# A change to a kernel

A Trainium2 kernel in raw Bass. Each change is traced through the code before it is run; then its result is given, and at the end why.

## The inputs

From the reference program:

~~~python
D_MODEL = 1024
BATCH = 1
SEQ = 512
DEPTH = 2
EPS = 1e-6
NEG_INF = -1e30
FORCED_SCORE = 1e9
NSA_HEADS = 8
NSA_KV_GROUPS = 2
NSA_HEAD_DIM = 64
CMP_BLOCK = 32
CMP_STRIDE = 16
CMP_HIDDEN = 256
SEL_BLOCK = 64
SEL_TOP_N = 16
WINDOW = 512
NSA_Q_BLOCK = 64
MLA_HEADS = 8
MLA_Q_RANK = 256
MLA_KV_RANK = 128
MLA_NOPE_DIM = 64
MLA_ROPE_DIM = 32
MLA_V_DIM = 64
ROPE_THETA = 10000.0
ATTN_Q_BLOCK = 128
REL_BUCKETS = 32
REL_MAX_DIST = 128
CONV_WIDTH = 3
D_FF = 2816
N_EXPERTS = 8
TOP_K = 2
D_FF_EXPERT = 1408
MOE_ROW_BLOCK = 256
NSA_Q_W = NSA_HEADS * NSA_HEAD_DIM
NSA_KV_W = NSA_KV_GROUPS * NSA_HEAD_DIM
NSA_GATE_W = NSA_HEADS * 3
EVEN_IN_SIZES = (NSA_Q_W,) + (NSA_KV_W,) * 6 + (NSA_GATE_W, MLA_Q_RANK, MLA_KV_RANK, MLA_ROPE_DIM)
EVEN_IN_W = sum(EVEN_IN_SIZES)
MIX_OUT_W = NSA_HEADS * NSA_HEAD_DIM + MLA_HEADS * MLA_V_DIM
DEPTH_2 = 1
CHUNK = 64
D_MIX = D_MODEL
LRU_WIDTH = D_MIX // 4
LRU_HEADS = 4
LRU_HEAD_DIM = LRU_WIDTH // LRU_HEADS
CONV_WIDTH_2 = 4
def setup_inputs(seed=0):
    out = dict(first_inputs(seed))
    for name, value in second_inputs(seed + 1).items():
        if name != "x":
            out[name + "_2"] = value
    return out
def setup_inputs(seed=0):
    import zlib
    import numpy as np
    out = dict(_drawn_inputs(seed))
    spreads = {}
    factors = {'nsa_q_norm': 6.854,
     'nsa_k_norm': 3.498,
     'mla_cq_norm': 3.376,
     'mla_ckv_norm': 3.224,
     'mla_q_norm': 4.216,
     'mla_k_norm': 4.639,
     'moe_b_router': 2.858,
     'norm1_g_2': 3.114,
     'lru_ba_2': 64.0,
     'lru_bx_2': 22.343,
     'lru_norm_g_2': 15.873,
     'fox_qnorm_g_2': 7.646,
     'fox_knorm_g_2': 7.891,
     'fox_norm_g_2': 14.781,
     'rwkv_w2_2': 8.0,
     'rwkv_a0_2': 5.802,
     'rwkv_kk_2': 145.45,
     'rwkv_ka_2': 6.065,
     'rwkv_ln_g_2': 33.444,
     'rwkv_ln_b_2': 35.089,
     'norm2_g_2': 3.843,
     'router_gb_2': 36.051,
     'router_eb_2': 37.465,
     'conv_b_2': 2.739}
    for name, (base, spread) in spreads.items():
        noise = np.random.default_rng([zlib.crc32(name.encode()), seed]).standard_normal(out[name].shape)
        drawn = base * np.exp(spread * noise) if base else spread * noise
        out[name] = jnp.asarray(drawn.astype(out[name].dtype))
    for name, factor in factors.items():
        out[name] = (out[name] * factor).astype(out[name].dtype)
    return out
~~~

## The kernel

This version passes the check below. Parts that the changes do not touch are left out, as marked.

~~~python
import math
from contextlib import ExitStack, contextmanager
import numpy as np
import concourse.bass as bass
from concourse import mybir
F32 = mybir.dt.float32
F32R = mybir.dt.float32r
ALU = mybir.AluOpType
ACT = mybir.ActivationFunctionType
AX = mybir.AxisListType
P = 128
SEQ, DM = 512, 1024
NT = SEQ // P
# ... lines 14 to 23 left out
class Steps:
    def __init__(self, eng, sem):
        self.eng, self.sem, self.n = eng, sem, 0
# ... lines 27 to 32 left out
def norm_transpose(nc, C, x, gain, xnT, xs, name, loads=None, gain_loaded=None):
# ... lines 34 to 78 left out
        rows = mem.enter_context(nc.sbuf_tensor(name + "_rows", [P, SEQ], F32))
# ... lines 80 to 120 left out
            nc.vector.tensor_copy(rows[0:n, :], PS[0:n, 0, :]).then_inc(s["copied"], 1)
# ... lines 122 to 141 left out
def products(nc, C, name, jobs, ready=None, chained=False, loads=None):
# ... lines 143 to 169 left out
def norm_features(nc, C, name, groups, eps=EPS):
    B = 4
    G = len(groups)
    batches = [range(a, min(a + B, G)) for a in range(0, G, B)]
    with ExitStack() as mem, stage(nc, name, "squared summed logged rstd steps normed") as (block, s):
        sq = mem.enter_context(nc.sbuf_tensor(name + "_sq", [P, 4, SEQ], F32))
        rs = mem.enter_context(nc.sbuf_tensor(name + "_rs", [P, 2 * B, SEQ], F32))
        tt = mem.enter_context(nc.sbuf_tensor(name + "_tt", [P, 2, SEQ], F32))
        ec = mem.enter_context(nc.sbuf_tensor(name + "_eps", [P, 1], F32))
# ... lines 179 to 182 left out
        def part(ap):
# ... lines 184 to 195 left out
                    nc.gpsimd.tensor_tensor(sq[rows, m % 4, 0:n], src, src, ALU.mult).then_inc(s["squared"], 1)
# ... lines 197 to 224 left out
        def _(dve):
# ... lines 226 to 240 left out
            for a in range(0, G, 2):
# ... lines 242 to 244 left out
                for g in gs:
                    rows, n = part(groups[g]["src"][0])
                    for src, gain, dst in zip(groups[g]["src"], groups[g]["gain"], groups[g]["dst"]):
                        nc.vector.scalar_tensor_tensor(out=dst, in0=src, scalar=gain, in1=rs[rows, g % (2 * B), 0:n],
                                                       op0=ALU.mult, op1=ALU.mult).then_inc(s["normed"], 1)
                dve.wait_ge(s["normed"], first[gs[-1] + 1])
def attention(nc, C, name, jobs, loads=None, beside=None):
# ... lines 252 to 254 left out
    with ExitStack() as mem, stage(
            nc, name, "scored biased maxed exped inv coef scaled turned placed valued stored " + (beside.sems if beside else "")) as (block, s):
# ... lines 257 to 262 left out
        for m in range(pairs):
            stores.append(stores[-1] + (1 if jobs[2 * m]["stop"] else 0))
        if loads is not None:
            @block.sync
            def _(sp):
                loads(sp, s) if beside else loads(sp)
        if beside:
            @block.gpsimd
            def _(pool):
                beside.pool(pool, s)
        @block.tensor
# ... lines 274 to 281 stand in the diff
                ins = nc.tensor.matmul(PS[:, u % 3, 0:(i + 1) * P], q[:, i * P:(i + 1) * P], k[:, 0:(i + 1) * P],
                                       start=True, stop=job["extra"] is None)
                if job["extra"] is not None:
                    ins = nc.tensor.matmul(PS[:, u % 3, 0:(i + 1) * P], job["extra"][0], job["extra"][1][:, 0:(i + 1) * P],
                                           start=False, stop=True)
                ins.then_inc(s["scored"], 1)
            def turn(u):
# ... lines 289 to 292 left out
                for kb in range(i + 1):
# ... lines 294 to 304 left out
                        nc.tensor.matmul(PS[job["rows"], bank, :], job["first"][0], job["first"][1], start=True, stop=False)
                for kb in range(NT):
                    for n, job in enumerate(both):
                        ins = nc.tensor.matmul(PS[job["rows"], bank, kb * P:SEQ], job["v"](kb), pT[:, (2 * m + n) % 4, kb, kb * P:SEQ],
                                               start=kb == 0 and start and job["first"] is None, stop=kb == NT - 1 and stop)
# ... lines 310 to 362 left out
        def _(dve):
# ... lines 364 to 399 left out
            done = 0
# ... lines 401 to 466 left out
def split_features(nc, C, name, xnT, xL, xH, jobs, plain=(), chained=False, loads=None, wH=None):
    RH = 2
    NP = len(plain)
    with ExitStack() as mem, stage(nc, name, "made taken steps x_high x_split high split") as (block, s):
# ... lines 471 to 513 left out
        def _(dve):
            steps = Steps(dve, s["steps"])
            def low(j):
# ... lines 517 to 538 left out
def gated_parts(nc, C, name, xnT, x, parts, F, wg, wu, wd):
    NF = F // P
    ND = 2 * NF
    UR, DR = 4, NF
    last_user = {c % UR: c for c in range(NF)}
    uses = [len(range(r, NF, UR)) for r in range(UR)]
    sems = ("xh xl up_high up_split up_free down_high down_split down_free made u_made silu hidden h_high h_split y_made y_taken "
            + " ".join(f"up{r}" for r in range(UR)) + " " + " ".join(f"down{r}" for r in range(DR)))
    with ExitStack() as mem, stage(nc, name, sems) as (block, s):
        def sb(n, shape, dt=F32R):
            return mem.enter_context(nc.sbuf_tensor(name + n, shape, dt))
# ... lines 550 to 554 left out
        upH, downH, hH, xH = sb("_upH", [P, UR, 2, KD, P]), sb("_downH", [P, DR, 512]), sb("_hH", [P, NF, SEQ]), sb("_xH", [P, KD, SEQ])
# ... lines 556 to 639 left out
        def _(dve):
# ... lines 641 to 645 left out
            with dve.Fori(0, parts) as e:
                def low(tile, whole, high, need, done):
# ... lines 648 to 680 left out
def plan_tiles(nc, mem, name, NC):
    return [mem.enter_context(nc.sbuf_tensor(name + n, shape, dt)) for n, shape, dt in
            (("_table", [P, 17], I32), ("_dests", [P, NC, NT], U32), ("_ids", [P, NT], U32))]
def plan_passes(nc, C, name, tiles, hits, NE, CAP, loads):
    Q = 16
    NC = len(hits)
    table, dests, ids = tiles
    def sb(n, shape, m):
        return m.enter_context(nc.sbuf_tensor(name + n, shape, F32))
    with ExitStack() as m2, stage(nc, name, "zeroed masked counted steps") as (block, s):
        before, mask = sb("_before", [P, P], m2), sb("_mask", [P, NT, NE], m2)
        cnt, t, le, qi = sb("_cnt", [P, NE], m2), sb("_t", [P, 4, NE], m2), sb("_le", [P, Q, NE], m2), sb("_qi", [P, Q], m2)
        tf, place, own, at = sb("_tf", [P, Q], m2), sb("_place", [P, NT, NE], m2), sb("_own", [P, NC, NT, NE], m2), sb("_at", [P, NC, NT], m2)
# ... lines 694 to 749 left out
class ExpertWeights:
    def __init__(self, nc, mem, name, F, wg, wu, wd, NW):
        self.NF, self.NW, self.HK = F // P, NW, KD // 2
        self.chunks = [(f, min(512, F - f)) for f in range(0, F, 512)]
        self.wg, self.wu, self.wd = wg, wu, wd
        self.items = [(m, c, half) for c in range(len(self.chunks)) for m in ("gate", "up") for half in range(2)]
        self.items += [("down", i, min(2, self.NF - i)) for i in range(0, self.NF, 2)]
        self.R, self.AHEAD, self.CUT = 6, 2, 2 if NW else 1
        assert len(self.items) % self.R == 0
        self.w = mem.enter_context(nc.sbuf_tensor(name + "_w", [P, self.R, self.HK * 512], F32))
        self.loaded = [nc.alloc_semaphore(f"{name}_loaded{r}") for r in range(self.R)]
# ... lines 761 to 765 left out
    def columns(self, tile, i, ring, kk):
        flat = tile[:, i % ring, 0:self.size(i)]
# ... lines 768 to 770 left out
    def load(self, sp, e, i):
        kind, c, n = self.items[i]
        flat, come = self.w[:, i % self.R, 0:self.size(i)], self.loaded[i % self.R]
# ... lines 774 to 783 left out
        for j in range(2):
            to = flat[:, j * self.size(i) // 2:(j + 1) * self.size(i) // 2]
# ... lines 786 to 789 left out
def sorted_passes(nc, C, name, x, xnT, ring, table, dests, ids, Q, NE, F, NW, OVER, weight):
# ... lines 791 to 799 left out
    NC = len(chunks)
    part = F // NW if NW else F
    pieces = [[(max(f, j * part), min(f + n, (j + 1) * part), j) for j in range(max(NW, 1)) if max(f, j * part) < min(f + n, (j + 1) * part)]
              for f, n in chunks]
    NI, S = len(items), 3 if OVER else 4
    after = lambda offset, last=NI - 1: {min(4 * c + offset, last): c for c in range(NC)}
# ... lines 806 to 814 left out
    sems = ("issued sorted idx_come x_come xg_high xg_low xg_over gathered gathered_over high split used free silu hid hid_over "
            "turned turned_over hT_high hT_done hTo_done o_act o_dve o_free stored cw steps " + " ".join(f"got{t}" for t in range(NT)))
    with ExitStack() as mem, stage(nc, name, sems) as (block, s):
        def sb(n, shape, dt=F32R):
            return mem.enter_context(nc.sbuf_tensor(name + n, shape, dt))
# ... lines 820 to 906 left out
        def _(pe):
# ... lines 908 to 923 left out
            with pe.Fori(0, n) as q:
# ... lines 925 to 969 left out
                for i, (kind, c, n_rows) in enumerate(items[4 * NC:], 4 * NC):
# ... lines 971 to 974 left out
                    for r in range(n_rows):
                        row = c + r
# ... lines 977 to 1053 left out
        def _(dve):
            def low(q, i):
# ... lines 1056 to 1136 left out
    C = Consts()
    C.PS = mem.enter_context(nc.psum_tensor("PS", [P, 8, 512], F32))
    C.ident = mem.enter_context(nc.sbuf_tensor("ident", [P, P], F32))
    C.ones = mem.enter_context(nc.sbuf_tensor("ones", [P, P], F32))
    C.ones64 = mem.enter_context(nc.sbuf_tensor("ones64", [P, P], F32))
    C.causal = mem.enter_context(nc.sbuf_tensor("causal", [P, P], F32))
    C.one = mem.enter_context(nc.sbuf_tensor("one", [P, 1], F32))
# ... lines 1144 to 1160 left out
NH, HD = 8, 64
# ... lines 1162 to 1179 left out
    half = ROT // 2
# ... lines 1181 to 1187 left out
def mixer_even(nc, C, D, x, xnT):
    with ExitStack() as mem:
        def sb(name, shape, m=mem):
            return m.enter_context(nc.sbuf_tensor("ev_" + name, shape, F32))
        yT = sb("yT", [P, 8, SEQ])
# ... lines 1193 to 1208 left out
        loaded = {n: nc.alloc_semaphore("ev_loaded_" + n) for n in "gx small x tables scratch bias zero w0 w1 w2 w3 w4 cmp mla rope".split()}
        pieces = [(Q0, KC0), (KC0, KS0), (KS0, KW0), (KW0, CQ0), (CQ0, EV_W)]
        with ExitStack() as memB:
# ... lines 1212 to 1217 left out
            with ExitStack() as memW:
                W = sb("W", [P, KD, EV_W], memW)
                WL = low_alias(nc, "ev_W_low", [P, KD, EV_W])
                win = D["ev_w_in"][0].rearrange("(p k) n -> p k n", k=KD)
                small = 0
# ... lines 1223 to 1236 left out
                def load_rest(sp):
                    nonlocal small
                    smalls = [(gcq[:, :], D["mla_cq_norm"][0].rearrange("(k p) -> p k", p=P)),
# ... lines 1240 to 1249 left out
                    small = 16 * len(smalls)
# ... lines 1251 to 1445 left out
        qz = xnT
# ... lines 1447 to 1470 left out
        jobs = []
# ... lines 1472 to 1534 left out
def mixer_odd(nc, C, D, x, xnT):
    TAPS = 3
    with ExitStack() as mem:
        def sb(name, shape, m=mem):
            return m.enter_context(nc.sbuf_tensor("od_" + name, shape, F32))
        yT = sb("yT", [P, 8, SEQ])
        yL = low_alias(nc, "od_yT_low", [P, 8, SEQ])
        gx, taps = sb("gx", [P, KD]), sb("taps", [P, TAPS, 8])
        memW = mem.enter_context(ExitStack())
        cg, cu, conv = sb("cg", [P, SEQ], memW), sb("cu", [P, 2, SEQ + TAPS - 1], memW), sb("conv", [P, 2, SEQ], memW)
        W = sb("W", [P, KD, 3 * DM], memW)
        WL = low_alias(nc, "od_W_low", [P, KD, 3 * DM])
        xH = memW.enter_context(nc.sbuf_tensor("od_xH", [P, KD, SEQ], F32R))
        loaded = {n: nc.alloc_semaphore("od_loaded_" + n) for n in "gx small w0 w1 w2 w3".split()}
        win = D["od_w_in"][0].rearrange("(p k) (s n) -> p k s n", k=KD, s=3)
# ... lines 1550 to 1583 left out
        jobs = []
# ... lines 1585 to 1602 left out
def make_index(nc, name, mem, n):
    index, low = (mem.enter_context(nc.sbuf_tensor(name + s, [P, NT, n], F32)) for s in ("_index", "_low"))
# ... lines 1605 to 1612 left out
def two_of(nc, C, name, mem, scores, n, picked=None):
    def sb(s, shape):
        return mem.enter_context(nc.sbuf_tensor(name + s, shape, F32))
    index, low = make_index(nc, name + "_index", mem, n)
# ... lines 1617 to 1636 left out
def moe_top2(nc, C, D, x, xnT):
    NE, F = D["moe_w_gate"].shape[1], D["moe_w_gate"].shape[3]
# ... lines 1639 to 1641 left out
    with ExitStack() as mem:
        def sb(name, shape, m=mem):
            return m.enter_context(nc.sbuf_tensor("moe_" + name, shape, F32))
        loaded, kept = nc.alloc_semaphore("moe_loaded"), nc.alloc_semaphore("moe_kept")
# ... lines 1646 to 1648 left out
        with ExitStack() as front:
# ... lines 1650 to 1659 left out
            Q = plan_passes(nc, C, "moe_plan", tiles, [one, two], NE, P + 32, lambda sp: sp.wait_ge(kept, 16 * NT))
# ... lines 1661 to 1663 left out
def ffn(nc, C, D, x, xnT):
    with ExitStack() as mem:
        gx = mem.enter_context(nc.sbuf_tensor("ffn_gx", [P, KD], F32))
# ... lines 1667 to 1675 left out
        F = D["ffn_w_gate"].shape[2] // parts
# ... lines 1677 to 1679 left out
def moe_groups(nc, C, D, x, xnT):
    NE, F = D["exp_w_gate_2"].shape[1], D["exp_w_gate_2"].shape[3]
    NG = D["router_gw_2"].shape[2]
# ... lines 1683 to 1685 left out
    with ExitStack() as mem:
        def sb(name, shape, m=mem):
            return m.enter_context(nc.sbuf_tensor("hm_" + name, shape, F32))
        loaded, kept = nc.alloc_semaphore("hm_loaded"), nc.alloc_semaphore("hm_kept")
        ring = ExpertWeights(nc, mem, "hm_pass", PG * F, lambda e, c: gv[e, c], lambda e, c: uv[e, c], lambda e: dv[e], PG)
        tiles = plan_tiles(nc, mem, "hm_plan", 1)
        with ExitStack() as front:
# ... lines 1693 to 1701 left out
            index, low = make_index(nc, "hm_index", front, NG)
# ... lines 1703 to 1736 left out
            Q = plan_passes(nc, C, "hm_plan", tiles, [group], NG, P, weights_kept)
# ... lines 1738 to 1740 left out
LW, FW, RW = 256, 512, 256
XA0, GA0, FQ0, FK0, FV0, FL0, PC0, IN_W = 0, 256, 512, 1024, 1536, 2048, 2056, 2952
CHUNK = 64
SUB = 16
def wkv_masks():
    r, c = np.arange(P)[:, None], np.arange(P)[None, :]
    same = lambda n: (r // n) == (c // n)
    return np.stack([same(SUB) & (r > c), same(SUB) & (r < c), same(2 * SUB) & ~same(SUB) & (r > c),
# ... lines 1749 to 1758 stand in the diff
    XG, FQ, FK, PA, PB = 1, 2, 3, 4, 5
    piece_of = [XG] * 4 + [FQ] * 4 + [FK] * 4 + [PA] * 4 + [PB] * 3
    last_job = {p: NV + max(j for j in range(NJ) if piece_of[j] == p) for p in (XG, FQ, FK)}
    GATE, NORM = 4, 4
    sems = ("made taken x_high x_split high split steps act lam soft conv gated sigm la curve gap root lru squared summed logged rstd newton normed "
            "shifted mixed bent copied decayed placed begun")
    with ExitStack() as mem, stage(nc, "s_in", sems) as (block, s):
        def sb(n, shape, dt=F32):
            return mem.enter_context(nc.sbuf_tensor("s_in_" + n, shape, dt))
# ... lines 1768 to 1774 stand in the diff
                return PA + ORDER[j - 12] // 4, ORDER[j - 12] % 4 * P
            return piece_of[j], (j - piece_of.index(piece_of[j])) * P
        def weights(j):
            p, a = columns(j)
            return W[:, p % 2, :, a:a + P]
        def weights_low(j):
            p, a = columns(j)
            return WL[:, p % 2, :, a:a + P]
        normal = [(fq, i, cols["fqg"]) for i in range(4)] + [(fk, i, cols["fkg"]) for i in range(4)]
        @block.sync
        def _(sp):
            for dst, src in smalls:
                sp.dma_start(dst, src, allow_slow_non_contiguous=True).then_inc(loaded["small"], 16)
            for p, need in ((FQ, NT), (FK, last_job[XG] + 1), (PA, last_job[FQ] + 1), (PB, last_job[FK] + 1)):
                a, b = pieces[p]
                sp.wait_ge(s["made"], need)
                sp.dma_start(W[:, p % 2, :, 0:b - a], win[:, :, a:b]).then_inc(loaded[f"w{p}"], 16)
                if p == FK:
                    sp.wait_ge(s["squared"], 1)
                    sp.wait_ge(s["decayed"], 1)
                    for m in range(4):
                        sp.dma_start(fk_even[HD:HD + 1, m], decay[2 * m:2 * m + 1]).then_inc(s["placed"], 16)
            sp.wait_ge(s["copied"], 4)
            for m in range(4):
                sp.dma_start(fk[0:1, m], decay[2 * m + 1:2 * m + 2]).then_inc(s["placed"], 16)
            sp.wait_ge(s["placed"], 128)
        @block.tensor
        def _(pe):
            def feature(j):
                n = NV + j
                pe.wait_ge(s["split"], j + 1)
                pe.wait_ge(s["taken"], n - NF + 1)
# ... lines 1807 to 1846 left out
        def _(act):
# ... lines 1848 to 1852 left out
            def roots(first, n, N):
                for g in range(first, first + n):
                    act.wait_ge(s["summed"], g + 1)
                    if g >= 4:
                        act.wait_ge(s["normed"], g - 3)
                    nc.scalar.activation(rs[:, g % 4], PS[:, NORM + g % 4, :], ACT.Ln, bias=ec[:, 0:1], scale=1.0 / N).then_inc(s["logged"], 1)
                for g in range(first, first + n):
                    act.wait_ge(s["logged"], g + 1)
                    nc.scalar.activation(rs[:, g % 4], rs[:, g % 4], ACT.Exp, scale=-0.5).then_inc(s["rstd"], 1)
            step = Steps(act, s["act"])
            for k in range(KD):
                nc.scalar.activation(xH[:, k], xnT[:, k], ACT.Copy).then_inc(s["x_high"], 1)
            for j in range(NJ):
                high(j)
                if j == 3:
# ... lines 1868 to 1871 left out
                    nc.scalar.activation(fl[:, :], fl[:, :], ACT.Ln, bias=C.one[0:8, 0:1]).then_inc(s["soft"], 1)
# ... lines 1873 to 1876 left out
                if j == 7:
                    act.wait_ge(s["la"], 2)
                    nc.scalar.activation(flat(h[:, :, :]), flat(la[:, :, :]), ACT.Tanh).then_inc(s["curve"], 1)
                    act.wait_ge(s["curve"], 1)
                    nc.scalar.activation(flat(la[:, :, :]), flat(la[:, :, :]), ACT.Exp).then_inc(s["curve"], 1)
                if j == 8:
                    act.wait_ge(s["gap"], 1)
                    nc.scalar.activation(flat(h[:, :, :]), flat(h[:, :, :]), ACT.Sqrt).then_inc(s["root"], 1)
                    nc.scalar.activation(flat(ga[:, :, :]), flat(ga[:, :, :]), ACT.Gelu_apprx_tanh).then_inc(s["root"], 1)
                if j == 11:
# ... lines 1887 to 1903 stand in the diff
                pool.wait_ge(s["taken"], NV + 4 + g + 1)
# ... lines 1905 to 1929 stand in the diff
            def low(j):
                dve.wait_ge(s["high"], j + 1)
                nc.vector.tensor_tensor(weights_low(j), weights(j), f32(wH[:, j % RH]), ALU.subtract).then_inc(s["split"], 1)
            def x_low(k):
                dve.wait_ge(s["x_high"], k + 1)
                nc.vector.tensor_tensor(xL[:, k], xnT[:, k], f32(xH[:, k]), ALU.subtract).then_inc(s["x_split"], 1)
            def newton(gs, N):
                for g in gs:
                    dve.wait_ge(s["rstd"], g + 1)
                    step.n += 1
                    nc.vector.scalar_tensor_tensor(out=tt[:, g % 2], in0=PS[:, NORM + g % 4, :], scalar=N * EPS, in1=rs[:, g % 4],
                                                   op0=ALU.add, op1=ALU.mult).then_inc(s["steps"], 1)
                dve.wait_ge(s["steps"], step.n)
                for g in gs:
                    step.n += 1
                    nc.vector.scalar_tensor_tensor(out=tt[:, g % 2], in0=tt[:, g % 2], scalar=-0.5 / N, in1=rs[:, g % 4],
                                                   op0=ALU.mult, op1=ALU.mult).then_inc(s["steps"], 1)
                dve.wait_ge(s["steps"], step.n)
                for g in gs:
                    nc.vector.scalar_tensor_tensor(out=rs[:, g % 4], in0=tt[:, g % 2], scalar=1.5, in1=rs[:, g % 4],
                                                   op0=ALU.add, op1=ALU.mult).then_inc(s["newton"], 1)
                dve.wait_ge(s["newton"], gs[-1] + 1)
            def normed(gs):
# ... lines 1953 to 1960 stand in the diff
                for k in range(1, 4):
                    ins = nc.vector.scalar_tensor_tensor(out=xc[:, i], in0=xa[:, i, k:k + SEQ], scalar=taps[:, k, i:i + 1],
                                                         in1=xc[:, i], op0=ALU.mult, op1=ALU.add)
                    if k < 3:
                        step(ins)
# ... lines 1966 to 1971 stand in the diff
            for t in range(NT):
                dve.wait_ge(s["made"], t + 1)
                nc.vector.tensor_copy(fv[:, t], PS[:, t, :]).then_inc(s["taken"], 1)
            dve.wait_ge(s["made"], NV)
            nc.vector.tensor_copy(fl[:, :], PS[0:8, 0, :]).then_inc(s["taken"], 1)
            for k in range(2):
                x_low(k)
            low(0)
            for k in range(2, KD):
                x_low(k)
            low(1)
            for j in range(NJ):
# ... lines 1984 to 1987 left out
                nc.vector.tensor_copy(features[j], PS[:, n % NF, :]).then_inc(s["taken"], 1)
                if j == 0:
                    dve.wait_ge(loaded["small"], small)
                    dve.wait_ge(s["taken"], n + 1)
# ... lines 1992 to 1994 left out
                    nc.vector.scalar_tensor_tensor(out=lc[:, 1], in0=lc[:, 0], scalar=-2.0, in1=cols["lam"][:, :], op0=ALU.mult,
                                                   op1=ALU.subtract).then_inc(s["lam"], 1)
                    step(nc.vector.tensor_scalar(lf[:, :], fl[:, :], -1.0, 0.0, ALU.mult, ALU.max))
                    nc.vector.scalar_tensor_tensor(out=fl[:, :], in0=lf[:, :], scalar=-2.0, in1=fl[:, :], op0=ALU.mult,
                                                   op1=ALU.subtract).then_inc(s["lam"], 1)
                    conv(0)
                if j == 1:
                    dve.wait_ge(s["taken"], n + 1)
# ... lines 2003 to 2027 left out
                if j == 7:
                    dve.wait_ge(s["root"], 2)
                    for half in range(2):
                        nc.vector.tensor_tensor(ga[:, half], xc[:, half], ga[:, half], ALU.mult).then_inc(s["lru"], 1)
# ... lines 2032 to 2042 left out
def mixer_second(nc, C, D, x, xnT):
    with ExitStack() as mem:
        def sb(name, shape, m=mem):
            return m.enter_context(nc.sbuf_tensor("s_" + name, shape, F32))
        yT = sb("yT", [P, 8, SEQ])
        yL = low_alias(nc, "s_yT_low", [P, 8, SEQ])
        pm = sb("pm", [P, 7, SEQ + 1])
        cols = {}
        for n, w in (("gx", KD), ("lng", 2), ("cb", 2), ("ba", 2), ("bx", 2), ("lam", 2), ("fqg", 1), ("fkg", 1), ("fng", 4),
                     ("mu", 7), ("w0", 2), ("a0", 2), ("kk", 2), ("ka", 2), ("rk", 2), ("rlg", 2), ("rlb", 2), ("fb", 1)):
            cols[n] = sb(n, [P, w])
        taps = sb("taps", [P, 4, 2])
        wa, wx = sb("wa", [P, 2, P]), sb("wx", [P, 2, P])
        low = sb("low", [P, 3, RW])
        loaded = {n: nc.alloc_semaphore("s_loaded_" + n) for n in "gx small wfl w0 w1 w2 w3 w4 w5 wkv".split()}
# ... lines 2058 to 2064 stand in the diff
        smalls += [(cols["fkg"][a:a + HD, :], column(D["fox_knorm_g_2"][0])) for a in (0, HD)]
        smalls += [(cols["fb"][0:8, :], column(D["fox_fb_2"][0])), (cols["lam"][:, :], tiles("lru_lambda_2")), (cols["cb"][:, :], tiles("conv_b_2"))]
        smalls += [(taps[:, i], D["conv_w_2"][0, i].rearrange("(j p) -> p j", p=P)) for i in range(4)]
        for a in (0, HD):
            for i in range(2):
                smalls += [(wa[a:a + HD, i, a:a + HD], D["lru_wa_2"][0, 2 * i + a // HD]),
                           (wx[a:a + HD, i, a:a + HD], D["lru_wx_2"][0, 2 * i + a // HD])]
        smalls += [(cols[c][:, :], tiles(n)) for c, n in (
            ("ba", "lru_ba_2"), ("bx", "lru_bx_2"), ("lng", "lru_norm_g_2"), ("fng", "fox_norm_g_2"), ("mu", "rwkv_mu_2"),
            ("w0", "rwkv_w0_2"), ("a0", "rwkv_a0_2"), ("kk", "rwkv_kk_2"), ("ka", "rwkv_ka_2"), ("rlg", "rwkv_ln_g_2"), ("rlb", "rwkv_ln_b_2"))]
        smalls += [(cols["rk"][:, :], D["rwkv_rk_2"][0].rearrange("(i a) d -> (a d) i", a=2))]
        smalls += [(low[0:32, 0], D["rwkv_w2_2"][0]), (low[32:64, 1], D["rwkv_a2_2"][0]), (low[64:128, 2], D["rwkv_g2_2"][0])]
        small = 16 * len(smalls)
        with ExitStack() as memW:
            xa, ga, fl = sb("xa", [P, 2, SEQ + 3], memW), sb("ga", [P, 2, SEQ], memW), sb("fl", [8, SEQ], memW)
            wfl, W = sb("wfl", [P, KD, 8], memW), sb("W", [P, 2, KD, 512], memW)
            WL = low_alias(nc, "s_W_low", [P, 2, KD, 512])
            with stage(nc, "s_load", "x") as (block, s):
# ... lines 2083 to 2086 left out
                def _(dve):
                    nc.vector.memset(wa[:, :, :], 0.0)
                    nc.vector.memset(wx[:, :, :], 0.0)
                    nc.vector.memset(xa[:, :, 0:3], 0.0)
                    nc.vector.memset(pm[:, :, 0:1], 0.0)
            def first_pieces(sp):
                for i in (0, 1):
                    a, b = pieces[i]
                    sp.dma_start(W[:, i], win[:, :, a:b]).then_inc(loaded[f"w{i}"], 16)
                    if i == 0:
                        sp.dma_start(wfl[:, :, :], win[:, :, FL0:FL0 + 8]).then_inc(loaded["wfl"], 16)
# ... lines 2098 to 2117 stand in the diff
        spare = [t[:, :, :].rearrange("p t (h c) -> p t h c", h=4) for t in (fq, fk, fk_even, fv)]
        rwkv(nc, C, D, yT, xnT, pm, cols, prep, spare, At, Bt, Kt, Rt, al, gl, bonus, eLx, enL, eL, masks)
        memF.close()
        wout = sb("wout", [P, 8, DM])
        woutL = low_alias(nc, "s_wout_low", [P, 8, DM])
        add_projection(nc, C, "s_out", yT, yL, wout, woutL, x, D["w_out_2"][0].rearrange("(k p) n -> p k n", p=P))
        nc.clear_and_free_semaphores(list(loaded.values()))
        nc.all_engine_barrier(sem_only=True)
def paired(nc, C, name, jobs, first=None):
    with stage(nc, name, "made taken steps") as (block, s):
        PS = C.PS
        @block.tensor
        def _(pe):
            for n, (after, items, take) in enumerate(jobs):
                need = max(after, n - 3)
                if need > 0:
                    pe.wait_ge(s["taken"], need)
# ... lines 2135 to 2141 left out
        @block.vector
        def _(dve):
            steps = Steps(dve, s["steps"])
            if first is not None:
                first(dve, steps)
            for n, (after, items, take) in enumerate(jobs):
                dve.wait_ge(s["made"], n + 1)
# ... lines 2149 to 2158 stand in the diff
    def flat(self, tile):
        return tile[:, :, :].rearrange("p a b -> p (a b)")
    def sync(self, sp, s, masks, D):
        sp.dma_start(masks[:, :, :], D["wkv_masks"].rearrange("m p c -> p m c")).then_inc(self.loaded, 16)
        sp.dma_start(self.restart[:, :], D["chunk_restart"]).then_inc(self.loaded, 16)
    def pool(self, pool, s):
        g, p, flat = self.nc.gpsimd, self.p, self.flat
# ... lines 2166 to 2189 stand in the diff
        done(g.tensor_tensor(self.al[:, :, :], self.al[:, :, :], p[:, 2:4], ALU.mult), "keyed", 1)
        pool.wait_ge(s["grown"], 3)
        g.tensor_tensor(self.Rt[:, :, :], p[:, 0:2], self.eL[:, :, :], ALU.mult)
        g.tensor_tensor(flat(self.Bt), flat(self.Bt), flat(self.enL), ALU.mult)
        g.tensor_tensor(flat(self.Kt), flat(self.al), flat(self.enL), ALU.mult)
        for m in range(4):
            pool.wait_ge(s["stored"], m + 1)
            if m == 1:
                pool.wait_ge(s["bonused"], 2)
            if m == 3:
                pool.wait_ge(s["normsum"], 1)
            g.tensor_tensor(self.squares[m], self.yT[:, 2 + m], self.yT[:, 2 + m], ALU.mult).then_inc(s["squared"], 1)
    def tensor(self, pe, s, u):
        t, PS, p, low, C = self.nc.tensor, self.C.PS, self.p, self.low, self.C
        if u == 0:
            for bank, i, part, rows in ((5, 0, 0, slice(0, 32)), (6, 1, 0, slice(0, 32)), (7, 0, 1, slice(32, 64)), (4, 1, 1, slice(32, 64))):
                t.matmul(PS[:, bank, :], low[rows, part, i * P:(i + 1) * P], p[rows, 6], start=True, stop=True).then_inc(s["first_low"], 1)
        if u == 2:
            pe.wait_ge(s["gates"], 2)
            for i in range(2):
                t.matmul(PS[:, 5 + i, :], low[HD:P, 2, i * P:(i + 1) * P], p[HD:P, 6], start=True, stop=True).then_inc(s["opened"], 1)
        if u == 3:
            pe.wait_ge(s["gates"], 4)
        if u == 6:
            pe.wait_ge(s["glc"], 2)
            pe.wait_ge(s["kk"], 3)
            for i in range(2):
# ... lines 2217 to 2229 stand in the diff
                ins = t.matmul(PS[:, 7, :], C.ones[:, :], self.squares[m], start=m == 0, stop=False)
            ins.then_inc(s["normsum"], 1)
    def tensor_end(self, pe, s):
        for m in (2, 3):
            pe.wait_ge(s["squared"], m + 1)
            ins = self.nc.tensor.matmul(self.C.PS[:, 7, :], self.C.ones[:, :], self.squares[m], start=False, stop=m == 3)
        ins.then_inc(s["normsum"], 1)
    def scalar(self, act, s, u):
        a, PS, flat, cols = self.nc.scalar, self.C.PS, self.flat, self.cols
        if u == 1:
            for n, (bank, dst, i, b) in enumerate(((5, self.enL, 0, "w0"), (6, self.enL, 1, "w0"), (7, self.al, 0, "a0"), (4, self.al, 1, "a0"))):
                act.wait_ge(s["first_low"], n + 1)
                a.activation(dst[:, i], PS[:, bank, :], ACT.Sigmoid, bias=cols[b][:, i:i + 1]).then_inc(s["gates"], 1)
        if u == 7:
            for i in range(2):
                act.wait_ge(s["summed_low"], i + 1)
                a.activation(self.rs[:, i], PS[:, 5 + i, :], ACT.Sqrt).then_inc(s["rooted"], 1)
        if u == 9:
            act.wait_ge(s["past"], 1)
            a.activation(flat(self.eLx), flat(self.eLx), ACT.Exp).then_inc(s["grown"], 1)
        if u == 11:
            a.activation(flat(self.enL), flat(self.eL), ACT.Exp, scale=-1.0).then_inc(s["grown"], 1)
        if u == 13:
            act.wait_ge(s["grown"], 2)
            a.activation(flat(self.eL), flat(self.eL), ACT.Exp).then_inc(s["grown"], 1)
    def scalar_end(self, act, s):
        act.wait_ge(s["normsum"], 2)
        act.wait_ge(s["unit"], 1)
        self.nc.scalar.activation(self.rs[:, 0], self.C.PS[:, 7, :], ACT.Ln, bias=self.ec[:, 0:1], scale=1.0 / FW).then_inc(s["nlog"], 1)
        act.wait_ge(s["nlog"], 1)
        self.nc.scalar.activation(self.rs[:, 0], self.rs[:, 0], ACT.Exp, scale=-0.5).then_inc(s["nroot"], 1)
    def vector(self, dve, s, u):
        v, PS, flat, cols, p = self.nc.vector, self.C.PS, self.flat, self.cols, self.p
        At, al, bonus = self.At, self.al, self.bonus
# ... lines 2264 to 2273 stand in the diff
        if u == 3:
            dve.wait_ge(s["gates"], 2)
            v.tensor_scalar(flat(self.enL), flat(self.enL), -math.exp(-0.5), None, ALU.mult).then_inc(s["steps_d"], 1)
        if u == 4:
            for i in range(2):
                dve.wait_ge(s["opened"], i + 1)
                v.tensor_copy(self.gl[:, i], PS[:, 5 + i, :]).then_inc(s["glc"], 1)
        if u in (5, 6):
            dve.wait_ge(s["steps_d"], 2)
            dve.wait_ge(self.loaded, 32)
            v.tensor_tensor_scan(self.eL[:, u - 5], self.restart[:, :], self.enL[:, u - 5], 0.0, ALU.mult, ALU.add).then_inc(s["cum"], 1)
# ... lines 2285 to 2310 stand in the diff
        dve.wait_ge(s["nroot"], 1)
        self.nc.vector.scalar_tensor_tensor(out=self.rs[:, 1], in0=self.C.PS[:, 7, :], scalar=FW * EPS, in1=self.rs[:, 0], op0=ALU.add, op1=ALU.mult)
    def finish_norm(self, dve, step):
        v, y, t = self.nc.vector, self.rs[:, 0], self.rs[:, 1]
        step(v.scalar_tensor_tensor(out=t, in0=t, scalar=-0.5 / FW, in1=y, op0=ALU.mult, op1=ALU.mult))
        step(v.scalar_tensor_tensor(out=y, in0=t, scalar=1.5, in1=y, op0=ALU.add, op1=ALU.mult))
        for m in range(4):
            v.scalar_tensor_tensor(out=self.yT[:, 2 + m], in0=self.yT[:, 2 + m], scalar=self.cols["fng"][:, m:m + 1], in1=y,
                                   op0=ALU.mult, op1=ALU.mult)
def rwkv(nc, C, D, yT, xnT, pm, cols, prep, spare, At, Bt, Kt, Rt, al, gl, bonus, eLx, enL, eL, masks):
    PR, HH = 2, 4
    with ExitStack() as mem:
        def sb(name, shape, m=mem):
            return m.enter_context(nc.sbuf_tensor("rw_" + name, shape, F32))
        p = pm[:, :, 1:]
        with ExitStack() as m:
# ... lines 2327 to 2337 left out
            S = sb("S", [P, 9, PR, HD], m)
# ... lines 2339 to 2387 left out
            def level(make):
                done = len(jobs)
# ... lines 2390 to 2396 left out
            done = len(jobs)
# ... lines 2398 to 2413 left out
            done = len(jobs)
# ... lines 2415 to 2461 left out
            done = len(jobs)
# ... lines 2463 to 2491 left out
def two_blocks(nc, D, out):
    stored = nc.alloc_semaphore("out_stored")
    with ExitStack() as mem:
        x = mem.enter_context(nc.sbuf_tensor("x", [P, NT, DM], F32))
        xnT = mem.enter_context(nc.sbuf_tensor("xnT", [P, KD, SEQ], F32))
        xL = low_alias(nc, "xnT_low", [P, KD, SEQ])
        C = make_consts(nc, mem)
        C.xL = xL
# ... lines 2500 to 2502 left out
        C.slots = {n: dram(n + "_slots", [a, 1], U32) for n, a in most.items()}
        C.made_rows = {n: dram(n + "_made", [a, DM]) for n, a in most.items()}
        C.token_rows = {n: dram(n + "_tokens", [SEQ, DM]) for n in most}
        C.token_weights = dram("hm_pass_token_weights", [SEQ, 4])
# ... lines 2507 to 2521 left out
    arrays, D = {}, {}
    for name, a in list(inputs.items()) + [(n, f()) for n, f in CONSTANTS.items()]:
        arrays[f"in_{name}"] = np.ascontiguousarray(a)
        D[name] = nc.dram_tensor(f"in_{name}", arrays[f"in_{name}"].shape, F32, kind="ExternalInput").ap()
# ... lines 2526 to 2529 left out
~~~

## The check

Each version is built for the chip and then run in the instruction-level simulator with its race detector on. The run must end, and the outputs must be finite and agree with the reference within bounds. A version can fail by a data race, a semaphore race, a deadlock, NaN or inf, wrong values, a read of memory that it has not written, or a refusal by the build. The simulator fills memory that was never written with NaN and refuses most reads of bytes that still belong to an earlier tile.

## Change 1, to the kernel above

~~~diff
--- before.py
+++ after.py
@@ -274,8 +274,6 @@
         def _(pe):
             def scores(u):
                 job, i = jobs[u // NT], u % NT
-                if beside and i == 0:
-                    pe.wait_ge(s["queried"], u // NT + 1)
                 if u >= 3:
                     pe.wait_ge(s["exped"], u - 2)
                 q, k = job["q"], job["k"]
@@ -1749,10 +1747,10 @@
                      same(CHUNK) & ~same(2 * SUB) & (r > c), same(CHUNK) & (r < c), same(CHUNK) & (r <= c)]).astype(np.float32)
 def chunk_restart():
     return np.broadcast_to((np.arange(SEQ) % CHUNK != 0).astype(np.float32), (P, SEQ)).copy()
-def second_inputs(nc, C, D, xnT, xH, win, W, WL, wfl, loaded, pieces, small, smalls, cols, taps, wa, wx, xa, ga, fq, fk, fk_even, fv, fl, pm, yT, decay):
+def second_inputs(nc, C, D, xnT, xH, win, W, WL, wfl, loaded, pieces, small, smalls, cols, taps, wa, wx, xa, ga, fq, fq_even, fk, fk_even, fv, fl, pm, yT, decay):
     xL, PS = C.xL, C.PS
     RH, NF, NV = 3, 4, NT + 1
-    ORDER = (6, 2, 3, 0, 1, 4, 5)
+    ORDER = (2, 3, 0, 1, 6, 4, 5)
     features = ([xa[:, i, 3:] for i in range(2)] + [ga[:, i] for i in range(2)] + [fq[:, i] for i in range(4)]
                 + [fk[:, i] for i in range(4)] + [pm[:, i, 1:] for i in ORDER])
     NJ = len(features)
@@ -1768,7 +1766,7 @@
         wH = sb("wH", [P, RH, KD, P], F32R)
         xc, r, i_, la, h = (sb(n, [P, 2, SEQ]) for n in ("xc", "r", "i", "la", "h"))
         lc, lf, ones_row = sb("lc", [P, 6, 2]), sb("lf", [8, SEQ]), sb("one_row", [8, SEQ])
-        sq, rs, tt, ec = sb("sq", [P, 4, SEQ]), sb("rs", [P, 4, SEQ]), sb("tt", [P, 2, SEQ]), sb("eps", [P, 1])
+        sq, rs, tt, ec = sb("sq", [P, 4, SEQ]), sb("rs", [P, 4, SEQ]), xa[:, :, 0:SEQ], sb("eps", [P, 1])
         flat = lambda ap: ap.rearrange("p a b -> p (a b)")
         def columns(j):
             if j >= 12:
@@ -1887,17 +1885,19 @@
                     roots(0, 4, HD)
                 if j == 15:
                     roots(4, 4, HD)
-                if j == 16:
-                    act.wait_ge(s["mixed"], 1)
+                if j == 17:
+                    roots(8, 1, LW)
+                if j == 18:
+                    act.wait_ge(s["mixed"], 5)
                     nc.scalar.activation(pm[0:32, 6, 1:], pm[0:32, 6, 1:], ACT.Tanh)
                     nc.scalar.activation(pm[HD:P, 6, 1:], pm[HD:P, 6, 1:], ACT.Sigmoid)
-                if j == 18:
-                    roots(8, 1, LW)
         @block.gpsimd
         def _(pool):
             begin = Steps(pool, s["begun"])
             begin(nc.gpsimd.memset(ec[:, :], EPS))
-            begin(nc.gpsimd.memset(fk_even[HD:P], 0.0))
+            nc.gpsimd.memset(fk_even[HD:P], 0.0)
+            begin(nc.gpsimd.memset(fq_even[HD:P], 0.0))
+            begin(nc.gpsimd.memset(fq_even[HD:HD + 1], 1.0))
             nc.gpsimd.memset(ones_row[:, :], 1.0).then_inc(s["squared"], 1)
             pool.wait_ge(s["squared"], 1)
             for g, (t, i, gain) in enumerate(normal):
@@ -1905,25 +1905,16 @@
                 if g >= 4:
                     pool.wait_ge(s["summed"], g - 3)
                 nc.gpsimd.tensor_tensor(sq[:, g % 4], t[:, i], t[:, i], ALU.mult).then_inc(s["squared"], 1)
-            def shift(m):
-                i = ORDER[m]
-                pool.wait_ge(s["taken"], NV + 12 + m + 1)
-                if m >= 2:
-                    pool.wait_ge(s["mixed"], m - 1)
-                nc.gpsimd.tensor_tensor(r[:, m % 2], pm[:, i, 0:SEQ], pm[:, i, 1:], ALU.subtract).then_inc(s["shifted"], 1)
-            shift(0)
+            pool.wait_ge(s["normed"], 4)
+            begin(nc.gpsimd.memset(fq[0:HD], 0.0))
+            begin(nc.gpsimd.memset(fq[0:1], 1.0))
             for half in range(2):
                 pool.wait_ge(s["lru"], half + 1)
                 pool.wait_ge(s["summed"], 5 + half)
                 nc.gpsimd.tensor_tensor(sq[:, half], ga[:, half], ga[:, half], ALU.mult).then_inc(s["squared"], 1)
-            shift(1)
-            pool.wait_ge(s["shifted"], 2)
             for i in range(4):
                 pool.wait_ge(s["normed"], 5 + i)
                 nc.gpsimd.tensor_copy(fk_even[0:HD, i], fk[0:HD, i]).then_inc(s["copied"], 1)
-            pool.wait_ge(s["copied"], 4)
-            for m in range(2, 6):
-                shift(m)
         @block.vector
         def _(dve):
             step = Steps(dve, s["steps"])
@@ -1953,8 +1944,14 @@
                 newton(gs, HD)
                 for g in gs:
                     t, i, gain = normal[g]
-                    nc.vector.scalar_tensor_tensor(out=t[:, i], in0=t[:, i], scalar=gain[:, 0:1], in1=rs[:, g % 4],
-                                                   op0=ALU.mult, op1=ALU.mult).then_inc(s["normed"], 1)
+                    if g < 4:
+                        for half, to in ((slice(0, HD), fq_even), (slice(HD, P), fq)):
+                            ins = nc.vector.scalar_tensor_tensor(out=to[half, i], in0=fq[half, i], scalar=gain[half, 0:1],
+                                                                 in1=rs[half, g % 4], op0=ALU.mult, op1=ALU.mult)
+                        ins.then_inc(s["normed"], 1)
+                    else:
+                        nc.vector.scalar_tensor_tensor(out=t[:, i], in0=t[:, i], scalar=gain[:, 0:1], in1=rs[:, g % 4],
+                                                       op0=ALU.mult, op1=ALU.mult).then_inc(s["normed"], 1)
                 dve.wait_ge(s["normed"], gs[-1] + 1)
             def conv(i):
                 step(nc.vector.tensor_scalar(xc[:, i], xa[:, i, 0:SEQ], taps[:, 0, i:i + 1], cols["cb"][:, i:i + 1], ALU.mult, ALU.add))
@@ -1966,6 +1963,8 @@
                 ins.then_inc(s["conv"], 1)
             def mix(m):
                 i = ORDER[m]
+                dve.wait_ge(s["taken"], NV + 12 + m + 1)
+                nc.vector.tensor_tensor(r[:, m % 2], pm[:, i, 0:SEQ], pm[:, i, 1:], ALU.subtract).then_inc(s["shifted"], 1)
                 dve.wait_ge(s["shifted"], m + 1)
                 nc.vector.scalar_tensor_tensor(out=pm[:, i, 1:], in0=r[:, m % 2], scalar=cols["mu"][:, i:i + 1], in1=pm[:, i, 1:],
                                                op0=ALU.mult, op1=ALU.add).then_inc(s["mixed"], 1)
@@ -2058,7 +2057,7 @@
         pieces = [(FV0, FL0), (XA0, FQ0), (FQ0, FK0), (FK0, FV0), (PC0, PC0 + 512), (PC0 + 512, IN_W)]
         memF = ExitStack()
         fq, fk, fv = sb("fq", [P, 4, SEQ], memF), sb("fk", [P, 4, SEQ], memF), sb("fv", [P, NT, SEQ], memF)
-        fk_even, decay = sb("fk_even", [P, 4, SEQ], memF), sb("decay", [8, SEQ], memF)
+        fk_even, fq_even, decay = sb("fk_even", [P, 4, SEQ], memF), sb("fq_even", [P, 4, SEQ], memF), sb("decay", [8, SEQ], memF)
         win = D["w_in_2"][0].rearrange("(p k) n -> p k n", k=KD)
         tiles = lambda n: D[n][0].rearrange("(i p) -> p i", p=P)
         smalls = [(cols["fqg"][a:a + HD, :], column(D["fox_qnorm_g_2"][0])) for a in (0, HD)]
@@ -2098,20 +2097,19 @@
             norm_transpose(nc, C, x, cols["gx"], xnT, yT[:, :, :].rearrange("p (t a) b -> p t (a b)", a=2), "s_norm",
                            first_pieces, (loaded["gx"], 16))
             second_inputs(nc, C, D, xnT, yL, win, W, WL, wfl, loaded, pieces, small, smalls, cols, taps, wa, wx, xa, ga,
-                          fq, fk, fk_even, fv, fl, pm, yT, decay)
+                          fq, fq_even, fk, fk_even, fv, fl, pm, yT, decay)
         At, Bt, Kt, Rt, al, gl, bonus, rs, eLx, enL, eL = (
             memF.enter_context(nc.sbuf_tensor("rw_" + n, [P, 2, SEQ], F32)) for n in
             ("At", "Bt", "Kt", "Rt", "al", "gl", "bonus", "rs", "eLx", "enL", "eL"))
         masks, ocol, ec = sb("rw_masks", [P, 6, P], memF), sb("rw_ocol", [P, 2], memF), sb("rw_eps", [P, 1], memF)
-        qz = xnT
         with ExitStack() as m:
             restart, shift = sb("restart", [P, SEQ], m), sb("shift", [P, SEQ], m)
-            prep = ThirdBranch(nc, C, pm, cols, low, fq, qz, yT, At, Bt, Kt, Rt, al, gl, bonus, rs, eLx, enL, eL, restart, ocol, ec, shift,
+            prep = ThirdBranch(nc, C, pm, cols, low, yT, At, Bt, Kt, Rt, al, gl, bonus, rs, eLx, enL, eL, restart, ocol, ec, shift,
                                loaded["wkv"])
             jobs = []
             for h in range(8):
                 half = slice(h % 2 * HD, h % 2 * HD + HD)
-                jobs.append(dict(q=qz[:, h], k=(fk_even, fk)[h % 2][:, h // 2], v=lambda kb, h=h: fv[:, kb, h * HD:(h + 1) * HD],
+                jobs.append(dict(q=(fq_even, fq)[h % 2][:, h // 2], k=(fk_even, fk)[h % 2][:, h // 2], v=lambda kb, h=h: fv[:, kb, h * HD:(h + 1) * HD],
                                  bias=C.causal[:, :], extra=None, gate=None, first=None, start=True, stop=True,
                                  rows=half, bank=h // 2 % 2, out=yT[:, 2 + h // 2]))
             attention(nc, C, "s_fox", jobs, lambda sp, s: prep.sync(sp, s, masks, D), prep)
@@ -2149,10 +2147,10 @@
                 take(PS[:, 2 * (n % 4):2 * (n % 4) + 2, :], steps).then_inc(s["taken"], 1)
                 dve.wait_ge(s["taken"], n + 1)
 class ThirdBranch:
-    sems = "queried shifted mixed kk first_low gates opened summed_low glc rooted cum past grown rows unit scaled_b affine keyed bonused bonus_sum bonus_done steps_d steps_a steps_p squared normsum nlog nroot"
-    def __init__(self, nc, C, pm, cols, low, fq, qz, yT, At, Bt, Kt, Rt, al, gl, bonus, rs, eLx, enL, eL, restart, ocol, ec, shift, loaded):
+    sems = "shifted mixed kk first_low gates opened summed_low glc rooted cum past grown unit scaled_b affine keyed bonused bonus_sum bonus_done steps_d steps_a steps_p squared normsum nlog nroot"
+    def __init__(self, nc, C, pm, cols, low, yT, At, Bt, Kt, Rt, al, gl, bonus, rs, eLx, enL, eL, restart, ocol, ec, shift, loaded):
         self.nc, self.C, self.pm, self.p, self.cols, self.low = nc, C, pm, pm[:, :, 1:], cols, low
-        self.fq, self.qz, self.yT = fq, qz, yT
+        self.yT = yT
         self.At, self.Bt, self.Kt, self.Rt, self.al, self.gl, self.bonus, self.rs = At, Bt, Kt, Rt, al, gl, bonus, rs
         self.eLx, self.enL, self.eL, self.restart, self.ocol, self.ec, self.shift, self.loaded = eLx, enL, eL, restart, ocol, ec, shift, loaded
         self.squares = [self.p[:, 6], self.p[:, 2], self.p[:, 3], self.p[:, 6]]
@@ -2166,24 +2164,10 @@
         def done(ins, name, n):
             ins.then_inc(s[name], 1)
             pool.wait_ge(s[name], n)
-        def query(h):
-            m, own = h // 2, slice(h % 2 * HD, h % 2 * HD + HD)
-            other, row = slice((1 - h % 2) * HD, (2 - h % 2) * HD), (1 - h % 2) * HD
-            done(g.memset(self.qz[other, h], 0.0), "rows", 2 * h + 1)
-            done(g.tensor_copy(self.qz[own, h], self.fq[own, m]), "rows", 2 * h + 2)
-            done(g.memset(self.qz[row:row + 1, h], 1.0), "queried", h + 1)
-        query(0)
-        query(1)
-        done(g.tensor_tensor(self.shift[:, :], self.pm[:, 5, 0:SEQ], p[:, 5], ALU.subtract), "shifted", 1)
-        query(2)
         pool.wait_ge(s["kk"], 2)
         done(g.tensor_tensor(flat(self.bonus), flat(self.At), flat(self.At), ALU.mult), "kk", 3)
-        for h in range(3, 6):
-            query(h)
         pool.wait_ge(s["cum"], 2)
         done(g.tensor_tensor(flat(self.eLx), flat(self.eL), flat(self.enL), ALU.subtract), "past", 1)
-        query(6)
-        query(7)
         pool.wait_ge(s["unit"], 1)
         done(g.tensor_tensor(flat(self.Bt), flat(self.At), flat(self.al), ALU.mult), "scaled_b", 1)
         pool.wait_ge(s["affine"], 2)
@@ -2217,13 +2201,13 @@
                 t.matmul(PS[:, 5 + i, :], C.ones64[:, :], self.bonus[:, i], start=True, stop=True).then_inc(s["summed_low"], 1)
         if u == 10:
             pe.wait_ge(s["rooted"], 2)
-        if u in (20, 23):
-            i = (u - 20) // 3
+        if u in (23, 26):
+            i = (u - 23) // 3
             pe.wait_ge(s["bonused"], i + 1)
             if i:
                 pe.wait_ge(s["bonus_done"], 1)
             t.matmul(PS[:, 7, :], C.ones64[:, :], self.bonus[:, i], start=True, stop=True).then_inc(s["bonus_sum"], 1)
-        if u == 27:
+        if u == 30:
             pe.wait_ge(s["bonus_done"], 2)
             for m in range(2):
                 pe.wait_ge(s["squared"], m + 1)
@@ -2264,10 +2248,12 @@
         if u == 0:
             v.memset(self.ec[:, :], EPS)
             v.tensor_scalar(self.ocol[:, :], cols["ka"][:, :], -1.0, 1.0, ALU.mult, ALU.add).then_inc(s["steps_d"], 1)
+        if u == 2:
+            v.tensor_tensor(self.shift[:, :], self.pm[:, 5, 0:SEQ], p[:, 5], ALU.subtract).then_inc(s["shifted"], 1)
         if u == 1:
             for i in range(2):
                 v.tensor_scalar(At[:, i], p[:, 2 + i], cols["kk"][:, i:i + 1], None, ALU.mult).then_inc(s["kk"], 1)
-        if u == 2:
+        if u == 3:
             dve.wait_ge(s["shifted"], 1)
             v.scalar_tensor_tensor(out=p[:, 5], in0=self.shift[:, :], scalar=cols["mu"][:, 5:6], in1=p[:, 5],
                                    op0=ALU.mult, op1=ALU.add).then_inc(s["mixed"], 1)
@@ -2285,26 +2271,27 @@
         if u == 9:
             dve.wait_ge(s["rooted"], 2)
             v.tensor_scalar(flat(self.rs), flat(self.rs), 1e-12, None, ALU.max).then_inc(s["steps_d"], 1)
-        if u == 10:
+        if u in (10, 11, 12, 13):
             dve.wait_ge(s["steps_d"], 3)
-            v.reciprocal(flat(self.rs), flat(self.rs)).then_inc(s["steps_d"], 1)
-        if u == 11:
-            dve.wait_ge(s["steps_d"], 4)
+            part = self.rs[:, (u - 10) // 2, (u - 10) % 2 * 256:(u - 10) % 2 * 256 + 256]
+            v.reciprocal(part, part).then_inc(s["steps_d"], 1)
+        if u == 14:
+            dve.wait_ge(s["steps_d"], 7)
             v.tensor_tensor(flat(At), flat(At), flat(self.rs), ALU.mult).then_inc(s["unit"], 1)
-        if u == 14:
+        if u == 17:
             dve.wait_ge(s["scaled_b"], 1)
             for i in range(2):
                 v.tensor_scalar(al[:, i], al[:, i], cols["ka"][:, i:i + 1], self.ocol[:, i:i + 1], ALU.mult, ALU.add).then_inc(s["affine"], 1)
-        if u == 15:
+        if u == 16:
             dve.wait_ge(s["grown"], 1)
             v.scalar_tensor_tensor(out=flat(At), in0=flat(At), scalar=-1.0, in1=flat(self.eLx), op0=ALU.mult, op1=ALU.mult)
-        if u in (17, 18):
-            i = u - 17
+        if u in (20, 21):
+            i = u - 20
             dve.wait_ge(s["keyed"], 1)
             v.scalar_tensor_tensor(out=bonus[:, i], in0=al[:, i], scalar=cols["rk"][:, i:i + 1], in1=p[:, i],
                                    op0=ALU.mult, op1=ALU.mult).then_inc(s["bonused"], 1)
-        if u in (21, 24):
-            i = (u - 21) // 3
+        if u in (24, 27):
+            i = (u - 24) // 3
             dve.wait_ge(s["bonus_sum"], i + 1)
             v.tensor_tensor(bonus[:, i], PS[:, 7, :], p[:, 4 + i], ALU.mult).then_inc(s["bonus_done"], 1)
     def vector_end(self, dve, s):
~~~

### Trace

1. The diff, hunk by hunk:
   - attention: PE loses the wait on `queried`.
   - second_inputs signature gains `fq_even`; `ORDER` becomes (2,3,0,1,6,4,5).
   - `tt` becomes `xa[:, :, 0:SEQ]`.
   - ACT: `roots(8, 1, LW)` moves from j 18 to 17; Tanh/Sigmoid of `pm[...,6]` moves to 18 with `mixed` 5.
   - Pool: memsets of `fq_even[HD:P]`, its row 64, later `fq[0:HD]`, `fq[0:1]`; `shift(m)` leaves.
   - DVE: normalized queries split by half into `fq_even` and `fq`; `mix` does its own subtraction into `r`.
   - mixer_second: `fq_even` [P,4,SEQ], 8 KiB; `qz` gone; q taken from `(fq_even, fq)[h % 2]`.
   - ThirdBranch: `query` and the `queried`/`rows` semaphores go; the pool subtraction into `shift` goes to DVE u 2; PE bank 7 work moves to u 23, 26, 30.
   - DVE: reciprocal in four parts at u 10 to 13, unit at 14, affine at 17, At times eLx at 16, bonus at 20, 21 and 24, 27.

2. Removed `queried` wait: do queries have their bytes before PE reads them? Head 0 reads `fq_even[:, 0]`: rows 0 to 63 from the DVE split, 64 to 127 zero, row 64 one. Head 1 reads `fq[:, 0]`: rows 64 to 127 in place, 0 to 63 zero, row 0 one. The keys have `decay` at row 64 of `fk_even` and row 0 of `fk`. These are produced in the preceding stage, so all bytes have a writer, and the algebra of the old `qz` is kept.

3. `fq[0:HD]` is cleared by Pool while DVE may read it? Pool first does `pool.wait_ge(s["normed"], 4)`. The increment for g = 3 sits on the second half's instruction, behind the read of `fq[0:64, 3]` on the same strict FIFO queue. Pool's own squares of fq precede. The four increments cover g 0 to 3. Both SBUF inputs of each half start in the same quadrant (0 or 64). This closes.

4. ORDER: j 12 to 15 give pm indices 2,3,0,1, all `//4` = 0, piece PA; j 16 to 18 give 6,4,5, piece PB, offsets 2*P, 0, P. This agrees with `[PA] * 4 + [PB] * 3`. PA sits in W slot 0 after the last FQ job, PB in slot 1 after the last FK job. Index 6 is m = 4, so `mixed` 5 is the right count for Tanh.

5. `mix(m)` for m = 0: wait `taken` 5+12+1 = 18, subtract into r[:,0], wait `shifted` 1, write `pm[:, 2, 1:]`. For m = 2, r[:,0] is rewritten behind DVE's own wait for `shifted` 2 in `mix(1)`, which covers its reader. m = 4 waits `taken` 22 and writes r[:,0] for pm index 6. The old mix needed the same `taken` through Pool, so its call already stood after that copy. No new cycle arises here.

6. `roots(8)` at j 17 waits `summed` 9 and `normed` 5 before `high(18)`. Could PE or DVE owe these only after job 18? The placements on PE and DVE are in lines left out; no finding can rest on them. The `tt` alias: the printed `conv(0)` reads `xa` at j 0 and newton needs `rstd`, first produced after ACT j 11. The last conv call is partly left out.

7. Space in the s_in stage, bytes per partition: x, xnT, yT 49152; four const squares and `one` 2052; pm 14364; cols 184; taps 32; wa, wx 2048; low 3072; five feature tensors 40960; decay 2048; xa 4120; ga 4096; fl 2048; wfl 256; W 32768; wH 12288; xc to h 20480; lc 48; lf and ones_row 4096; sq, rs 16384; ec 4. Sum 210500 against 208 KiB = 212992. It fits by 2492 less unprinted constants and padding; with a separate `tt` of 4096 it would not. The attention stage total cannot be formed from printed lines.

8. ThirdBranch DVE counts. `steps_d`: u 0 gives 1, u 3 gives 2, u 9 gives 3. At u 10, 11, 12, 13 the parts are rs[:,0,0:256], rs[:,0,256:512], rs[:,1,0:256], rs[:,1,256:512], giving 4 to 7. u 14 waits 7. The parts are disjoint and the count is exact. `shift` is written at u 2 and read at u 3 after `shifted` 1, fine.

9. Bank 7: PE u 23 sums bonus 0 after `bonused` 1 (DVE u 20), DVE reads at u 24; PE u 26 waits `bonus_done` 1, DVE reads at 27; PE u 30 waits `bonus_done` 2. Every hook is reached, and the distances between hooks of PE and DVE are the old ones. Closed.

10. Now `At`. Writers and readers after u 13: DVE u 14 `v.tensor_tensor(flat(At), flat(At), flat(self.rs), ALU.mult).then_inc(s["unit"], 1)`; Pool `pool.wait_ge(s["unit"], 1)` then `done(g.tensor_tensor(flat(self.Bt), flat(self.At), flat(self.al), ALU.mult), "scaled_b", 1)`, a read of all of At; DVE u 16 `scalar_tensor_tensor(out=flat(At), in0=flat(At), ...)`, a write of all of At. Is that write ordered after Pool's read? Before the change u 14 held `dve.wait_ge(s["scaled_b"], 1)` and At was overwritten at u 15, behind it. Now that wait stands at u 17, and the overwrite at u 16 comes first on the queue.

11. Can another wait supply the order? u 16 itself waits `grown` 1, raised by ACT at its u 9 after `past` 1, which Pool raised before it even waited for `unit`. So `grown` 1 says nothing of the Bt product. Attention's own waits for scores and softmax run through PE and ACT. Their hooks: PE u 10 waits `rooted`, PE u 23 waits `bonused`; ACT u 11 has none, u 13 waits `grown` 2. None waits on `scaled_b`, `keyed` or later Pool work before DVE u 16. `stored` runs towards Pool, not back. No chain leads from Pool's read of At to the DVE write. The order of u in code text does not help, since hook 16 is called before hook 17. The Trainium skill's architecture overview states that engines run independently and meet only through semaphores. Two units of attention work in between give a time gap, not an order.

12. Remaining: al affine at u 17 does wait `scaled_b`, so al is safe; bonus at u 20 waits `keyed`. Only At lost its guard.

13. Weighing: the s_in space margin and the hidden placement for roots(8) are possible faults only. The At overwrite at u 16 against Pool's read for Bt is unordered in every schedule, and a detector working from semaphore order should report it. Should the write land first, Bt would also be wrong in value, but the race is the forecast first failure.

Verdict before the run: it fails with a data race (chance of passing: 5 in 100).

### Result

The version failed with a data race.

~~~text
RaceCondition: Single-core race (core 0)
WRITE(rw_At) without proper synchronization with prior op READ(rw_At) which is Pool instruction #174, but this WRITE is only synchronized with Pool instructions through #173.
Prior Instruction I-11371 :  PL TensorTensor wait:S[s_fox_unit]>=1 out=[dt.float32@rw_Bt_set:[[1024, 128], [1, 1024]]] in=[dt.float32@rw_At_set:[[1024, 128], [1, 1024]], dt.float32@rw_al_set:[[1024, 128], [1, 1024]]] op=AluOpType.mult  update:S[s_fox_scaled_b]++1
Current Instruction I-12114 : DVE TensorScalarPtr wait:S[s_fox_grown]>=1 out=[dt.float32@rw_At_set:[[1024, 128], [1, 1024]]] in=[dt.float32@rw_At_set:[[1024, 128], [1, 1024]], -1, dt.float32@rw_eLx_set:[[1024, 128], [1, 1024]]] op0=AluOpType.mult reverse0=False op1=AluOpType.mult reverse1=False apply_transpose=False is_tensor_scalar_addr=False is_scalar_tensor_tensor=True is_tensor_tensor_scan=False negate_second_output=False 
~~~

## Trying a fix

Steps 10 and 11 found this fault. Pool #174 (I-11371) is the Bt product that reads rw_At and raises s_fox_scaled_b; I-12114 is the u 16 overwrite, which waits only for s_fox_grown. It must also wait for scaled_b 1.

~~~diff
--- before.py
+++ after.py
@@ -2284,4 +2284,5 @@
                 v.tensor_scalar(al[:, i], al[:, i], cols["ka"][:, i:i + 1], self.ocol[:, i:i + 1], ALU.mult, ALU.add).then_inc(s["affine"], 1)
         if u == 16:
+            dve.wait_ge(s["scaled_b"], 1)
             dve.wait_ge(s["grown"], 1)
             v.scalar_tensor_tensor(out=flat(At), in0=flat(At), scalar=-1.0, in1=flat(self.eLx), op0=ALU.mult, op1=ALU.mult)
~~~

Pool raises scaled_b on the Bt product itself, so the overwrite of At now stands behind that read. Pool needs only unit 1, from DVE u 14, and earlier events to get there, so the wait closes no cycle. No count or space total changes, and al keeps its own wait at u 17. The remaining risk is a later fault that the first one hid, in the bonus hooks, the norm sums or the left-out lines. Chance of passing: 87 in 100.

The patched version passed the check.

The pass confirms that waiting for `scaled_b` before `At` is overwritten closes the race; the patched version was not run on a chip. The patch cures the fault and adds only order that the data needs. The same wait at `u == 17` is now redundant, though harmless. It gives up part of the spacing: DVE waits for Pool's product two hooks after `unit` instead of three. Moving the overwrite to a hook after `u == 17` would also put it behind a wait for `scaled_b`, as it was before the change.

## Why change 1 failed

Before the change, `dve.wait_ge(s["scaled_b"], 1)` stood in the `u == 14` block and the overwrite in `u == 15`, so one wait covered both `al` and `At`. The change moved the wait to `u == 17` but the overwrite only to `u == 16`, so the overwrite now came first on DVE's queue.

The rule comes from the code and agrees with the Trainium skill's architecture overview: engines run independently and are ordered only through semaphores. A chip is exposed too: if DVE wrote first, `Bt` would be built from the scaled `At`.

The trace in hindsight. The verdict was right, and by the reported cause. Steps 10 and 11 decided it, and both hold. The space sum recounts to 210500 bytes, 2492 below 212992, and the `steps_d` values 4 to 7 agree with the wait for 7.

Step 6 left open the placements of `roots(8, 1, LW)` and the last `conv` call, and step 7 the unprinted constants. The patched version keeps these placements, the `tt` alias and the allocations, and adds only one wait. Its pass settles those doubts for the check, not for a chip.

To carry over. When numbered hooks on one engine are renumbered, list every buffer that each moved wait protected, and check that each overwrite of those buffers is still ordered after the reads it must follow, by that wait or by another. Here `scaled_b` guarded `At` as well as `al`.
